# A change to a kernel

A Trainium2 kernel in raw Bass. Each change is traced through the code before it is run; then its result is given, and at the end why.

## The inputs

From the reference program:

~~~python
D_MODEL = 2048
BATCH = 1
SEQ = 512
DEPTH = 2
D_MIX = D_MODEL
SSD_WIDTH = D_MIX // 2
SSD_HEAD_DIM = 64
SSD_HEADS = SSD_WIDTH // SSD_HEAD_DIM
SSD_GROUPS = 2
SSD_STATE = 128
SSD_CONV = 4
SSD_CHUNK = 128
SSD_CONV_DIM = SSD_WIDTH + 2 * SSD_GROUPS * SSD_STATE
CFM_WIDTH = D_MIX // 4
CFM_KERNEL = 31
ATT_WIDTH = D_MIX // 4
ATT_HEAD_DIM = 64
ATT_V_DIM = 2 * ATT_HEAD_DIM
ATT_HEADS = ATT_WIDTH // ATT_V_DIM
Q_BLOCK = 128
ROPE_THETA = 10000.0
EPS = 1e-6
SPLIT_SIZES = (
    SSD_WIDTH,
    SSD_CONV_DIM,
    SSD_HEADS,
    CFM_WIDTH,
    CFM_WIDTH,
    CFM_WIDTH,
    ATT_HEADS * 2 * ATT_HEAD_DIM,
    ATT_HEADS * 2 * ATT_HEAD_DIM,
    ATT_HEADS * ATT_V_DIM,
    ATT_WIDTH,
)
D_IN = 6160
DEPTH_2 = 1
PLE_DIM = 256
ATT_HEADS_2 = 16
ATT_HD = 64
ATT_W = ATT_HEADS_2 * ATT_HD
ROT_DIM = ATT_HD // 4
ROPE_THETA_2 = 500000.0
DILATION_CFG = ((128, 1), (512, 4), (2048, 16))
HG_HEADS = 8
HG_DK = 128
HG_DV = 128
HG_W = HG_HEADS * HG_DV
HG_CHUNK = 64
def setup_inputs(seed=0):
    out = dict(first_inputs(seed))
    for name, value in second_inputs(seed + 1).items():
        if name != "x":
            out[name + "_2"] = value
    return out
def setup_inputs(seed=0):
    import zlib
    import numpy as np
    out = dict(_drawn_inputs(seed))
    spreads = {}
    factors = {'norm_w': 3.254,
     'ssd_conv_b': 3.446,
     'ssd_norm_w': 5.198,
     'cfm_conv_b': 8.0,
     'cfm_ln_w': 8.0,
     'cfm_ln_b': 8.0,
     'att_q_norm_w': 8.0,
     'att_k_norm_w': 8.0,
     'att_lambda_q1': 2.686,
     'att_lambda_k1': 4.326,
     'att_lambda_q2': 5.711,
     'att_lambda_k2': 8.0,
     'att_subln_w': 8.0,
     'lb_fwd_2': 64.0,
     'lb_bwd_2': 64.0,
     'ssd_d': 8.0,
     'g_pre_2': 5.572,
     'g_post_2': 8.0,
     'g_hg_2': 8.0,
     'g_ple_2': 7.817}
    for name, (base, spread) in spreads.items():
        noise = np.random.default_rng([zlib.crc32(name.encode()), seed]).standard_normal(out[name].shape)
        drawn = base * np.exp(spread * noise) if base else spread * noise
        out[name] = __import__('jax').numpy.asarray(drawn.astype(out[name].dtype))
    for name, factor in factors.items():
        out[name] = (out[name] * factor).astype(out[name].dtype)
    return out
~~~

## The kernel

This version passes the check below. Parts that the changes do not touch are left out, as marked.

~~~python
import math
from contextlib import ExitStack
import numpy as np
import concourse.bass as bass
from concourse import mybir
F32 = mybir.dt.float32
F32R = mybir.dt.float32r
I32 = mybir.dt.int32
ALU = mybir.AluOpType
ACT = mybir.ActivationFunctionType
AX = mybir.AxisListType
P = 128
T = 512
D = 2048
KT = D // P
NC = T // P
DEPTH = 2
EPS = 1e-6
SSD_W, SSD_H, SSD_HD = 1024, 16, 64
COL_XBC = SSD_W
# ... lines 21 to 29 left out
    at, out = 0, {}
# ... lines 31 to 39 left out
CON, NCON = _columns([("ident", P), ("ones", P), ("tri", P), ("pick", SSD_H)])
# ... lines 41 to 51 left out
    def inc(self, *event):
        self.value += self.step
        if event:
            self.when[event] = self.value
        return self.sem, self.step
    def mark(self, *event):
        self.when[event] = self.value
    def at(self, *event):
        return self.sem, self.when.get(event, 1)
    def now(self):
        return self.sem, self.value
# ... lines 63 to 65 left out
class Signals:
    def __init__(self, ctx, nc, when):
        def signal(name, step=1):
            return Signal(ctx.enter_context(nc.semaphore(f"s_{name}")), when.setdefault(name, {}), step)
        self.unit, self.pe, self.act, self.dve = signal("unit"), signal("pe"), signal("act"), signal("dve")
        self.hi, self.lo = signal("hi"), signal("lo")
        self.piece = [[signal(f"piece{b}{n}", 16) for n in range(PIECES)] for b in range(2)]
        self.half = [signal(f"half{n}", 16) for n in "qk"]
        self.raw = [signal(f"raw{b}", 16) for b in range(2)]
        self.con, self.con1, self.par, self.wd, self.pos, self.p = (signal(n, 16) for n in ("con", "con1", "par", "wd", "pos", "p"))
# ... lines 76 to 82 stand in the diff
    return [("k", l, h + 1), ("v", l, h + 1), ("q", l, h + 2) if h < 2 else ("az", l, 0)]
def band_after(i):
    return ([(n, 2, i + 1) for n in ("bq", "bk", "bv", "bg")] if i < 7
            else [(n, 2, 0) for n in ("hf", "hb", "hq", "hv")])
def rec_after(j):
    return ([(n, 2, j + 1) for n in ("hf", "hb", "hq", "hv")] if j < 7 else []) + [("hg", 2, j)]
def _numbered():
# ... lines 90 to 107 left out
    return {name: u for u, name in enumerate(names)}
UNIT = _numbered()
N_UNITS = len(UNIT)
FIRST = {l: [("bc", l, v) for v in range(4)] for l in range(DEPTH)}
FIRST[2] = [(n, 2, 0) for n in ("bq", "bk", "bv", "bg")]
UNSCALED = [name for names in FIRST.values() for name in names]
BY_DVE = frozenset(u for name, u in UNIT.items() if (name[0] == "wo" and name[1] < DEPTH) or name in UNSCALED)
def _banks():
    bank, last, held = {}, {}, {}
    for name, u in UNIT.items():
# ... lines 118 to 123 left out
        elif name in UNSCALED and FIRST[l].index(name) >= 2:
            b = {2: 4, 3: 2}[FIRST[l].index(name)]
        bank[u], last[u], held[b] = b, held.get(b), u
    return bank, last
BANK, LAST = _banks()
PAIRS = [(names[n], names[n + 1]) for names in FIRST.values() for n in (0, 2)]
PAIRS += [(("wo", l, KT - 2), ("wo", l, KT - 1)) for l in range(DEPTH)]
PAIRED = frozenset(UNIT[pair[0]] for pair in PAIRS)
# ... lines 132 to 137 stand in the diff
CS16 = [slice(k * P, (k + 1) * P) for k in range(KT)]
M31 = CFM_K - 1
CS = [slice(c * P, (c + 1) * P) for c in range(NC)]
SBUF_END = 229344
def par1(m, name, j=0, n=1):
    return m.par1[:, PAR1[name] + j:PAR1[name] + j + n]
def par2(m, name, j=0, n=1):
    return m.par2[:, PAR2[name] + j:PAR2[name] + j + n]
def gain(m, stage):
    return par1(m, "norm_w", 0, KT) if stage < DEPTH else par2(m, "g_pre", 0, KT)
# ... lines 148 to 155 left out
class Memory:
    def __init__(self, ctx, nc):
        self.nc, self.at = nc, (nc.sbuf_base + 31) // 32 * 32
        big = self.tile
        self.xT = big("xT", [P, KT, T])
        self.y = self.xT
# ... lines 162 to 165 left out
        self.con = big("con", [P, NCON])
        self.ident, self.ones, self.tri = (cols(self.con, CON, n, P) for n in ("ident", "ones", "tri"))
        self.pick = cols(self.con, CON, "pick", SSD_H)
        self.sumsq, self.newton = big("sumsq", [P, T]), big("newton", [P, T])
        self.raw_m = [big(f"raw{n}", [P, MARGIN + T]) for n in range(5)]
        self.raw = [r[:, MARGIN:] for r in self.raw_m]
        self.par1, self.par2 = big("par1", [P, NPAR1]), big("par2", [P, NPAR2])
# ... lines 173 to 175 left out
        self.bank = [ctx.enter_context(nc.psum_tensor(f"bank{b}", [P, T], F32)) for b in range(8)]
        self.base = self.at
        self.at = SBUF_END - 4 * NCON1
        self.con1 = big("con1", [P, NCON1])
        self.first, self.norm = First(self), Norm(self)
# ... lines 181 to 189 left out
        self.at += (size + 31) // 32 * 32
        return t
    def stage(self, prefix):
        self.at = self.base
# ... lines 194 to 202 stand in the diff
        self.y = t("y", [P, KT, T])
        self.rs, self.tmp, self.root = m.rs_ssd, m.raw[4], m.bank[6]
        self.end = m.at
class Ssd:
    def __init__(self, m):
# ... lines 208 to 216 left out
        m.at = m.norm.end
# ... lines 218 to 239 left out
        m.at = m.cfm.uc_end
        self.wT = [t(f"wT{b}", [P, NC, P]) for b in range(2)]
        m.at = m.cfm.end
# ... lines 243 to 251 left out
        self.sq = [m.bank[2 + b] for b in range(2)]
# ... lines 253 to 259 left out
        m.at = m.norm.end
# ... lines 261 to 263 left out
        self.con = t("con2", [P, NCON2])
# ... lines 265 to 276 left out
        m.at = m.band.low_end
        self.gx = t("gx", [P, 2, T])
        assert m.at <= m.norm.end
        m.at = m.norm.end
# ... lines 281 to 289 left out
class Last:
# ... lines 291 to 298 left out
        self.sq = [m.bank[4 + b] for b in range(2)]
# ... lines 300 to 305 left out
    def turned(self, j):
# ... lines 307 to 313 left out
def tensor_engine(nc, m, s):
    t, bank = nc.tensor, m.bank
# ... lines 316 to 321 left out
    def tiles(u, lo, hi):
        b = u % 2
        for k in range(lo, hi):
            if k % (KT // PIECES) == 0:
                t.wait_ge(*s.lo.at(u, k // (KT // PIECES)))
# ... lines 327 to 329 left out
        if hi == KT:
            mm.then_inc(*s.unit.inc(u))
        return mm
    def unit(name, part=0, parts=1):
        u, size = UNIT[name], KT // parts
        if part == 0:
            begin(u)
        tiles(u, part * size, part * size + size)
    def quarters(names, lo, hi):
        for k in range(lo, hi):
            unit(names[k // 4], k % 4, 4)
    def behind(names, stage, lo, hi, free=None):
        us = [UNIT[name] for name in names]
        if lo == 0:
            for u in us:
                begin(u)
        for k in range(lo, hi):
            if stage is not None:
                t.wait_ge(*dve.at("h_lo", stage, k))
            for u in us:
                mm = tiles(u, k, k + 1)
            if k < KT - 1 and (free is not None or k % 4 == 3):
                mm.then_inc(*pe.inc("free", free, k))
            if k < KT - 1 and k % 4 == 3:
# ... lines 354 to 375 stand in the diff
        mean_square("norm", stage)
        behind(FIRST[stage][0:2], ("raw", stage), 4, KT)
    def ssd(l):
# ... lines 379 to 384 stand in the diff
                                  start=(k == 0 and h is m.h_lo), stop=(k == KT - 4 and h is m.h_hi))
        mm.then_inc(*pe.inc("dt_parts", l))
        t.wait_ge(*dve.at("ms", "norm", l))
        behind(FIRST[l][2:4], None, 0, 2, l)
        t.wait_ge(*act.at("dt_parts", l))
        t.matmul(bank[3][0:SSD_H, :], m.pick, q.parts[:, :], start=True, stop=True).then_inc(*pe.inc("dt", l))
        behind(FIRST[l][2:4], None, 2, 4, l)
        t.wait_ge(*dve.at("lqk", l))
        t.matmul(bank[5][:, 0:2], m.ones[0:64, :], m.lqk[0:64, :], start=True, stop=True).then_inc(*pe.inc("lam", l))
        behind(FIRST[l][2:4], None, 4, KT, l)
        behind([("x", l, 0)], l, 0, KT)
# ... lines 396 to 399 left out
        for v, src in enumerate((q.s[4], q.s[6], q.s[7])):
            for c in range(NC):
                at = (v * NC + c) * SSD_H
                mm = t.transpose(bank[3][:, at:at + SSD_H], src[:, CS[c]], m.ident[0:SSD_H, 0:SSD_H])
        mm.then_inc(*pe.inc("tok", l))
        for g in range(2):
# ... lines 406 to 408 left out
            for c in range(NC):
                mm = t.transpose(bank[2][:, CS[c]], q.bcT[:, g, CS[c]], m.ident)
            mm.then_inc(*pe.inc("bt", l, g))
            t.wait_ge(*act.at("tok", l))
            for c in range(NC):
                mm = t.matmul(bank[3 + g][:, CS[c]], q.bcT[:, g, CS[c]], q.bcT[:, 2 + g, CS[c]], start=True, stop=True)
# ... lines 415 to 417 left out
        def turn(i, g):
            t.wait_ge(*dve.at("xs", l, i, g))
            for c in range(NC):
                mm = t.transpose(bank[2][:, CS[c]], q.xsT[:, CS[c]], m.ident)
            mm.then_inc(*pe.inc("xt", l, i, g))
# ... lines 423 to 502 left out
    def mean_of_head(l, h, n):
# ... lines 504 to 506 left out
        elif h == 0:
            t.wait_ge(*s.con1.at("con1"))
# ... lines 509 to 512 left out
        t.wait_ge(*act.at("sq", l, h, n))
# ... lines 514 to 520 left out
    def attention(l):
# ... lines 522 to 556 left out
        def freeing(name, part):
# ... lines 558 to 561 left out
            mm.then_inc(*pe.inc("read", l, part))
# ... lines 563 to 625 left out
    def banded():
        q = m.band
        t.wait_ge(*dve.at("ms", "norm", 2))
# ... lines 629 to 637 left out
        def scores(n):
# ... lines 639 to 642 left out
            for hh in range(2):
                r = slice(64 * hh, 64 * hh + 64)
                t.matmul(bank[4 + hh][:, :], q.qk[0][r, CS[qb]], q.qk[1][r, :], start=True, stop=True).then_inc(
# ... lines 646 to 686 left out
    def recurrent():
# ... lines 688 to 734 left out
        def freeing(name, part):
# ... lines 736 to 739 left out
            mm.then_inc(*pe.inc("read", 2, part))
# ... lines 741 to 793 left out
    def last():
# ... lines 795 to 805 left out
        def product(j):
# ... lines 807 to 817 left out
            for k in range(2):
                mm = t.matmul(bank[bk][:, :], q.w[j // 4 % 2][:, k, CS[j % 4]], q.pT[k], start=(k == 0), stop=(k == 1))
            mm.then_inc(*pe.inc("wpp", j))
        def turn_back(k):
            t.wait_ge(*(act.at("turned", "x", k - 2) if k >= 2 else act.at("e", 7 - 2 * k)))
            for c in range(NC):
                mm = t.transpose(bank[6 + k % 2][:, CS[c]], m.xT[:, k, CS[c]], m.ident)
            mm.then_inc(*pe.inc("turned", "x", k))
        def turn_gated(j):
            t.wait_ge(*act.at("gained", j))
            if j < 2:
                t.wait_ge(*act.at("turned", "x", KT - 2 + j))
            else:
                t.wait_ge(*act.at("turned", "z", j - 2))
            for c in range(NC):
                mm = t.transpose(bank[6 + j % 2][:, CS[c]], q.gained[j % 2][:, CS[c]], m.ident)
            mm.then_inc(*pe.inc("turned", "z", j))
        product(0)
        product(1)
        t.wait_ge(*dve.at("sumsq", 2, KT - 1))
        mean_square("post")
        for j in range(2, 8):
            product(j)
        for k in range(KT):
            behind((("pg", 2, 0), ("pg", 2, 1)), "post", k, k + 1)
# ... lines 843 to 848 left out
            unit(("pg", 2, j), 1, 2)
        turn_gated(KT - 2)
        t.wait_ge(*dve.at("sumsq", 3, KT - 1))
        for c in range(NC):
# ... lines 853 to 859 stand in the diff
        ssd(l)
        conformer(l)
        attention(l)
        out_product(l)
    norm(2)
# ... lines 865 to 867 left out
def scalar_engine(nc, io, m, s):
    a, bank = nc.scalar, m.bank
# ... lines 870 to 874 left out
    def evac(name, dst):
# ... lines 876 to 878 left out
        a.activation(dst, bank[BANK[u]][:, :], ACT.Copy).then_inc(*act.inc("evac", u))
# ... lines 880 to 883 left out
    def silu_parts(src, half, th, *name):
        a.wait_ge(*act.now())
        a.activation(half, src, ACT.Copy, scale=0.5).then_inc(*act.inc())
        a.wait_ge(*act.now())
        a.activation(th, src, ACT.Tanh, scale=0.5).then_inc(*act.inc("silu", *name))
    def keep_x(stage, j):
        if j % 4 == 3:
            at = slice(j - 3, j + 1)
            a.dma_start(io["xs"][at, :, :].rearrange("a p n -> p a n"), m.xT[:, at, :]).then_inc(*s.xs.inc("x", stage))
    def fetch_x(stage):
# ... lines 894 to 923 stand in the diff
        q = m.norm
        for j in range(lo, hi):
            a.wait_ge(*dve.at("y", stage, j))
            a.wait_ge(*(pe.at("free", stage, j) if j < KT - 1 else s.unit.at(UNIT[FIRST[stage][3]])))
            a.wait_ge(*act.now())
            a.activation(m.h_hi[:, j, :], q.y[:, j, :], ACT.Copy).then_inc(*act.inc("h_hi", stage, j))
    def ssd(l):
# ... lines 931 to 934 left out
        rstd(m.norm.rs[:, :], m.norm.tmp, "norm", l)
        a.wait_ge(*pe.at("dt_parts", l))
        a.wait_ge(*act.now())
        a.activation(q.parts[:, :], bank[3][:, :], ACT.Copy).then_inc(*act.inc("dt_parts", l))
        norm(l, 0, 4)
# ... lines 940 to 949 left out
        a.activation(dd[:, 0:1], m.par1[0:SSD_H, PAR1["a_log"]:PAR1["a_log"] + 1], ACT.Exp).then_inc(*act.inc("A", l))
        norm(l, 4, 8)
# ... lines 952 to 954 left out
        norm(l, 8, KT)
# ... lines 956 to 964 left out
        a.dma_start(io["acs"], cs).then_inc(*s.acs.inc(l))
# ... lines 966 to 970 left out
        a.activation(q.tok[:, :, :, :].rearrange("p a c h -> p (a c h)"), bank[3][:, 0:3 * NC * SSD_H],
                     ACT.Copy).then_inc(*act.inc("tok", l))
        for g in range(2):
            a.wait_ge(*pe.at("bt", l, g))
            a.wait_ge(*act.now())
            a.activation(q.btok[:, g, :, :], chunks(bank[2][:, :]), ACT.Copy).then_inc(*act.inc("btok", l, g))
        evac(("z", l, 4), m.raw[3])
        fence("decays", l)
        def load_decays(n):
            j = n // 2 + n % 2 * 4
            a.dma_start(q.abc[:, :, :], io["acs"][2 * j:2 * j + 2, :].partition_broadcast(P)).then_inc(*s.abc.inc(l, n))
# ... lines 982 to 986 left out
        def open_z(i, g):
            a.wait_ge(*dve.at("xs", l, i, g))
# ... lines 989 to 1011 left out
        def square_y(i, g):
# ... lines 1013 to 1016 left out
            a.activation(q.ysq[:, :], m.y[:, i + 4 * g, :], ACT.Square).then_inc(*act.inc("ysq", l, i, g))
# ... lines 1018 to 1046 left out
    def conformer(l):
        q = m.cfm
        fence("cfm", l)
        def gate(c):
# ... lines 1051 to 1056 left out
            a.activation(q.tmp[:, :], m.raw[0], ACT.Copy, scale=0.5).then_inc(*act.inc("gate", l, c))
# ... lines 1058 to 1074 left out
        a.activation(q.mu[:, :], bank[2][:, :], ACT.Copy, scale=1.0 / 512).then_inc(*act.inc("mu", l))
        sq = (q.th, q.tmp)
        for c in range(NT):
# ... lines 1078 to 1081 left out
            a.activation(sq[c % 2][:, :], q.uc[:, c, :], ACT.Square).then_inc(*act.inc("csq", l, c))
# ... lines 1083 to 1089 left out
        for p in range(2):
            a.wait_ge(*dve.at("divided", l, p))
            for c in (2 * p, 2 * p + 1):
                a.wait_ge(*act.now())
                a.activation(q.uc[:, c, :], q.uc[:, c, :], ACT.Identity, scale=par1(m, "ln_w", c),
                             bias=par1(m, "ln_b", c)).then_inc(*act.inc("affine", l, c))
# ... lines 1096 to 1100 left out
    def square(l, h, n):
        q = m.att
        if h:
            a.wait_ge(*dve.at("qk", l, h - 1, 1))
        a.wait_ge(*act.at("evac", UNIT["qk"[n], l, h]))
        a.wait_ge(*act.now())
        a.activation(q.tq[n][:, :], m.raw[n], ACT.Square).then_inc(*act.inc("sq", l, h, n))
# ... lines 1108 to 1116 left out
        for at in (0, 64):
            for dst, src in ((at, at + 32), (at + 32, at)):
                a.dma_start(q.tq[n][dst:dst + 32, :], q.uq[n][src:src + 32, :]).then_inc(*s.half[n].inc("att", l, h))
    def attention(l):
        q = m.att
        fence("att", l)
        def values_in(h):
            a.wait_ge(*pe.at("vt", l, h))
            a.wait_ge(*act.now())
            a.activation(q.vtok[:, :, :], chunks(bank[2 if h else 6][:, :]), ACT.Copy).then_inc(*act.inc("vtok", l, h))
# ... lines 1127 to 1139 left out
        def turn(h, qb):
# ... lines 1141 to 1143 left out
            a.activation(q.wT[b][:, 0:qb + 1, :], chunks((bank[3], bank[7])[b][:, 0:(qb + 1) * P]),
                         ACT.Copy).then_inc(*act.inc("wT", l, n))
        def output(h):
# ... lines 1147 to 1150 left out
            a.activation(q.t0[:, :], bank[6][:, :], ACT.Square).then_inc(*act.inc("osq", l, h))
            a.wait_ge(*act.now())
            a.activation(m.y[:, 12 + h, :], bank[6][:, :], ACT.Copy).then_inc(*act.inc("oT", l, h))
# ... lines 1154 to 1190 left out
        stage = ("out", l)
# ... lines 1192 to 1208 left out
    def out_product(l):
        fence("out", l)
        if l == 0:
            a.dma_start(m.par1[:, :], io["par1"][1, :, :]).then_inc(*s.par.inc(1))
            a.dma_start(m.ssd.wd[:, :, :], io["wdt"][1, :, :, :]).then_inc(*s.wd.inc(1))
        else:
            a.dma_start(m.band.con[:, :], io["con2"]).then_inc(*s.con.inc("con2"))
            a.dma_start(m.band.sc[0][0][:, :].bitcast(I32), io["pos"].rearrange("a t -> (a t)").partition_broadcast(P)).then_inc(
                *s.pos.inc("pos"))
        def square_x(j):
            a.wait_ge(*dve.at("evac", UNIT["wo", l, j]))
            if j >= 2:
                a.wait_ge(*dve.at("sumsq", l, j - 2))
            a.wait_ge(*act.now())
            a.activation(m.out.sq[j % 2][:, :], m.xT[:, j, :], ACT.Square).then_inc(*act.inc("xsq", l, j))
# ... lines 1224 to 1226 left out
        a.wait_ge(*(s.par.at(1) if l == 0 else s.par2.at(2)))
# ... lines 1228 to 1253 left out
    def banded():
# ... lines 1255 to 1269 left out
        a.activation(m.newton[:, 16:48], m.newton[:, 16:48], ACT.Exp).then_inc(*act.inc("lb_exp"))
# ... lines 1271 to 1282 left out
        def values_in(i):
            a.wait_ge(*pe.at("vt", 2, i))
            a.wait_ge(*act.now())
            a.activation(q.vtok[:, :, :], chunks(bank[7][:, :]), ACT.Copy).then_inc(*act.inc("vtok", 2, i))
# ... lines 1287 to 1296 left out
        def turn(n):
            for hh, ps in enumerate((bank[6], bank[3])):
                a.wait_ge(*pe.at("turn", 2, n, hh))
                a.wait_ge(*act.now())
                a.activation(q.wT[hh][:, :, CS[n % NC]], chunks(ps[:, :]), ACT.Copy).then_inc(*act.inc("wT", 2, n, hh))
# ... lines 1302 to 1327 left out
    def recurrent():
        q = m.rec
        fence("rec")
        a.dma_start(q.lev[:, :], io["con3"]).then_inc(*s.con.inc("con3"))
        def open_gate(j):
# ... lines 1333 to 1336 left out
            a.activation(m.sumsq[:, :], m.raw[4], ACT.Tanh, scale=0.5).then_inc(*act.inc("silu", "hg", j))
        def values_in(j):
            a.wait_ge(*pe.at("vt", 3, j))
            a.wait_ge(*act.now())
            a.activation(q.vtok[:, :, :], chunks(bank[2][:, :]), ACT.Copy).then_inc(*act.inc("vtok", 3, j))
# ... lines 1342 to 1358 left out
        def near(j):
            a.wait_ge(*dve.at("near", j))
            for x in range(0, P, 32):
                a.wait_ge(*act.now())
                a.activation(q.diag[x:x + 32, :, x:x + 32], q.near[x:x + 32, :].rearrange("p (c n) -> p c n", n=32),
                             ACT.Copy).then_inc(*act.inc("near", j))
        def far_small(j):
# ... lines 1366 to 1368 left out
            for n, (src, f1) in enumerate(((Q(0, 2), w[0]), (Q(0, 3), w[1]), (q.small[:, 1, :], w[0]), (Q(1, 0), w[2]),
                                           (Q(1, 1), w[3]), (q.small[:, 3, :], w[3]))):
                a.wait_ge(*act.now())
                a.activation(q.small[:, n, :], src, ACT.Copy, scale=f1).then_inc(*act.inc("q2", j))
# ... lines 1373 to 1379 left out
        def gather(j):
            a.wait_ge(*pe.at("level", j, 7))
            for c in range(NC):
                a.wait_ge(*act.now())
                a.activation(q.am[c], bank[3 + c][:, :], ACT.Copy).then_inc(*act.inc("am", j))
        def output(j):
            a.wait_ge(*pe.at("o", 3, j))
            a.wait_ge(*act.now())
            a.activation(m.y[:, 8 + j, :], bank[2][:, :], ACT.Copy).then_inc(*act.inc("oT", 3, j))
# ... lines 1389 to 1391 left out
            a.activation(q.th[0][:, :], m.y[:, 8 + j, :], ACT.Square).then_inc(*act.inc("osq", 3, j))
# ... lines 1393 to 1435 left out
        stage = ("out", 2)
# ... lines 1437 to 1457 left out
    def last():
        q = m.last
        fence("last")
        a.dma_start(q.pin, io["p"].rearrange("(c p) d -> p c d", p=P)).then_inc(*s.p.inc("p"))
        def load_wpp(n):
            a.dma_start(q.w[n % 2], io["wpp"][:, :, n * T:(n + 1) * T]).then_inc(*s.wpp[n % 2].inc(n))
        def root_table():
            a.activation(q.step[:, :], m.ones[:, 0:2 * NC], ACT.Abs_reciprocal_sqrt).then_inc(*act.inc())
        def keep_product(j):
# ... lines 1467 to 1470 left out
            a.activation(q.e[j], bank[product_bank(j)][:, :], ACT.Copy).then_inc(*act.inc("e", j))
        def post_hi(j):
            a.wait_ge(*dve.at("x", j))
            a.wait_ge(*act.now())
            a.activation(m.h_hi[:, j, :], m.xT[:, j, :], ACT.Copy).then_inc(*act.inc("h_hi", "post", j))
        def turned_x(j):
            a.wait_ge(*pe.at("turned", "x", j))
            a.wait_ge(*act.now())
            a.activation(m.xT[:, j, :], bank[6 + j % 2][:, :], ACT.Copy).then_inc(*act.inc("turned", "x", j))
        def turned_z(j):
            a.wait_ge(*pe.at("turned", "z", j))
            a.wait_ge(*act.now())
            a.activation(q.turned(j), chunks(bank[6 + j % 2][:, :]), ACT.Copy).then_inc(*act.inc("turned", "z", j))
        load_wpp(0)
        load_wpp(1)
        for j in range(KT):
            u = UNIT["wo", 2, j]
            if j == 8:
                for k in range(2):
                    a.wait_ge(*pe.at("pt", k))
                    a.wait_ge(*act.now())
                    a.activation(q.pT[k], bank[2 + k][:, :], ACT.Copy).then_inc(*act.inc("pT", k))
# ... lines 1493 to 1495 left out
            if j >= 2:
                a.wait_ge(*dve.at("sumsq", 2, j - 2))
            a.wait_ge(*act.now())
            a.activation(q.sq[j % 2][:, :], bank[BANK[u]][:, :], ACT.Square).then_inc(*act.inc("zsq", j))
            a.wait_ge(*act.now())
            a.activation(q.z[:, j, :], bank[BANK[u]][:, :], ACT.Copy, scale=par2(m, "g_post", j)).then_inc(*act.inc("evac", u))
# ... lines 1502 to 1525 left out
        for j in range(KT):
# ... lines 1527 to 1535 left out
            if j >= 2:
                a.wait_ge(*dve.at("sumsq", 3, j - 2))
            a.wait_ge(*act.now())
            a.activation(q.sq[b][:, :], q.e[j], ACT.Square).then_inc(*act.inc("psq", j))
            if j >= 2:
                a.wait_ge(*pe.at("turned", "z", j - 2))
            a.wait_ge(*act.now())
            a.activation(q.gained[b], q.e[j], ACT.Copy, scale=par2(m, "g_ple", j)).then_inc(*act.inc("gained", j))
        turned_z(KT - 3)
        root_table()
# ... lines 1546 to 1552 stand in the diff
        attention(l)
        out_product(l)
    banded()
    recurrent()
    last()
def vector_engine(nc, m, s):
    v, bank = nc.vector, m.bank
# ... lines 1560 to 1567 left out
    def rstd(dst, tmp, *name):
        v.wait_ge(*act.at("rs", *name))
        v.wait_ge(*dve.now())
        v.tensor_tensor(m.newton[:, :], dst, dst, ALU.mult).then_inc(*dve.inc())
        v.wait_ge(*dve.now())
        v.scalar_tensor_tensor(m.newton[:, :], m.newton[:, :], -0.5, tmp, ALU.mult, ALU.mult).then_inc(*dve.inc())
        v.wait_ge(*dve.now())
        v.scalar_tensor_tensor(dst, m.newton[:, :], 1.5, dst, ALU.add, ALU.mult).then_inc(*dve.inc("rstd", *name))
        v.wait_ge(*dve.now())
    def add_square(sq, *name):
        v.wait_ge(*dve.now())
        v.tensor_tensor(m.sumsq[:, :], m.sumsq[:, :], sq, ALU.add).then_inc(*dve.inc(*name))
    def zero_sumsq():
        v.wait_ge(*dve.now())
        v.memset(m.sumsq[:, :], 0.0).then_inc(*dve.inc())
# ... lines 1583 to 1591 left out
    def low_flat(stage, lo, hi, y=m.y, rounded=None):
        v.wait_ge(*act.at("h_hi", stage, lo if rounded is None else rounded))
        v.wait_ge(*dve.now())
        v.tensor_tensor(flat(m.h_lo[:, lo:hi, :]), flat(y[:, lo:hi, :]), flat(m.h_hi[:, lo:hi, :]).bitcast(F32), ALU.subtract).then_inc(
# ... lines 1596 to 1611 stand in the diff
        v.scalar_tensor_tensor(m.h_lo[:, j, :], m.xT[:, j, :], gain(m, stage)[:, j:j + 1], m.h_hi[:, j, :].bitcast(F32), ALU.mult,
                               ALU.subtract).then_inc(*dve.inc("h_lo", ("raw", stage), j))
    def root(stage):
        q = m.norm
        v.wait_ge(*pe.at("ms", "norm", stage))
        rstd_sum(q.tmp, bank[2][:, :], 1.0 / D, "norm", stage)
        v.wait_ge(*act.at("rs", "norm", stage))
        v.wait_ge(*dve.now())
        v.tensor_tensor(m.newton[:, :], q.rs[:, :], q.rs[:, :], ALU.mult).then_inc(*dve.inc())
        v.wait_ge(*dve.now())
        v.scalar_tensor_tensor(m.newton[:, :], m.newton[:, :], -0.5, q.tmp, ALU.mult, ALU.mult).then_inc(*dve.inc())
        v.wait_ge(*dve.now())
        v.scalar_tensor_tensor(q.root[:, :], m.newton[:, :], 1.5, q.rs[:, :], ALU.add, ALU.mult).then_inc(*dve.inc())
        v.scalar_tensor_tensor(q.rs[:, :], m.newton[:, :], 1.5, q.rs[:, :], ALU.add, ALU.mult).then_inc(
            *dve.inc("rstd", "norm", stage))
        v.wait_ge(*dve.now())
    def scaled_x(stage, lo, hi):
        q = m.norm
        for j in range(lo, hi):
            v.wait_ge(*dve.now())
            v.scalar_tensor_tensor(q.y[:, j, :], m.xT[:, j, :], gain(m, stage)[:, j:j + 1], q.root[:, :], ALU.mult,
                                   ALU.mult).then_inc(*dve.inc("y", stage, j))
    def scaled_units(stage, lo, hi):
        for n in range(lo, hi):
            u = UNIT[FIRST[stage][n]]
            v.wait_ge(*s.unit.at(u))
            v.wait_ge(*dve.now())
            v.tensor_tensor(m.raw[n], bank[BANK[u]][:, :], m.norm.rs[:, :], ALU.mult).then_inc(*dve.inc("evac", u))
    def lows(stage, lo, hi):
        for j in range(lo, hi, 4):
            low_flat(stage, j, j + 4, m.norm.y, j + 3)
    def ssd(l):
# ... lines 1644 to 1653 left out
        v.tensor_tensor(m.lqk[0:64, :], par1(m, "lq", 0, 2)[0:64, :], par1(m, "lk", 0, 2)[0:64, :], ALU.mult).then_inc(
# ... lines 1655 to 1670 left out
        v.tensor_tensor(u, bank[3][0:SSD_H, :], m.norm.rs[0:SSD_H, :], ALU.mult).then_inc(*dve.inc())
        v.wait_ge(*dve.now())
        v.tensor_scalar(u, u, m.par1[0:SSD_H, PAR1["dt_bias"]:PAR1["dt_bias"] + 1], None, ALU.add).then_inc(*dve.inc("dt_u", l))
# ... lines 1674 to 1718 left out
        for c in range(NC):
            v.wait_ge(*dve.now())
            v.tensor_tensor_scan(cs[:, CS[c]], w1[:, CS[c]], av[:, CS[c]], 0.0, ALU.mult, ALU.add).then_inc(
# ... lines 1722 to 1728 left out
        v.tensor_tensor(m.lam[:, 2:3], m.lam[:, 2:3], par1(m, "lam_init"), ALU.subtract).then_inc(*dve.inc())
        v.wait_ge(*dve.now())
        v.tensor_tensor(m.lam[:, 3:4], par1(m, "subln"), par1(m, "one_minus"), ALU.mult).then_inc(*dve.inc())
# ... lines 1732 to 1742 left out
        def convolve(i, g):
            j, x = i + 4 * g, 2 * g
            v.wait_ge(*act.at("evac", UNIT["x", l, j]))
            conv(m.raw_m[x], lambda k: par1(m, "conv_w", j * SSD_K + k), par1(m, "conv_b", j), i, g)
        def open_x(i, g):
            silu(q.xsT[:, :], q.half[:, :], q.th[:, :], "xs", l, i, g)
            dve.mark("xs", l, i, g)
        def tokens(i, g):
# ... lines 1751 to 1754 left out
            v.wait_ge(*pe.at("xt", l, i, g))
# ... lines 1756 to 1775 left out
                    v.wait_ge(*dve.now())
                    v.scalar_tensor_tensor(q.st[:, c, hs], q.st[:, c - 1, hs], q.tot[:, hh, c:c + 1],
                                           bank[3][:, c * P + 64 * hh:c * P + 64 * hh + 64], ALU.mult,
                                           ALU.add).then_inc(*dve.inc("st", l, i, g))
# ... lines 1780 to 1786 stand in the diff
                *dve.inc())
        def far(i, g):
            j = i + 4 * g
            v.wait_ge(*pe.at("off", l, i, g))
# ... lines 1791 to 1797 left out
        def square_y(i, g):
            v.wait_ge(*act.at("ysq", l, i, g))
            add_square(q.ysq[:, :], "ysum", l, i, g)
# ... lines 1801 to 1803 left out
        for n, at in enumerate(order):
# ... lines 1805 to 1819 left out
    def conformer(l):
# ... lines 1821 to 1856 left out
        sq = (q.th, q.tmp)
# ... lines 1858 to 1882 left out
    def unit_of_head(l, h, n):
# ... lines 1884 to 1886 left out
        v.scalar_tensor_tensor(q.uq[n][:, :], m.raw[n], par1(m, ("qn", "kn")[n]), q.tq[n][:, :], ALU.mult, ALU.mult).then_inc(
            *dve.inc("unit", l, h, n))
    def cosines(l, h, n):
        q = m.att
        if n == 0:
            v.wait_ge(*s.con1.at("con1"))
# ... lines 1893 to 1973 left out
        stage = ("out", l)
# ... lines 1975 to 1984 left out
    def out_product(l):
        fence("out", l)
        zero_sumsq()
        def add_x(j):
            u = UNIT["wo", l, j]
            v.wait_ge(*s.unit.at(u))
            if j % 4 == 0:
                v.wait_ge(*s.xr[j // 4].at(l))
            v.wait_ge(*dve.now())
            v.tensor_tensor(m.xT[:, j, :], bank[BANK[u]][:, :], m.xT[:, j, :], ALU.add).then_inc(*dve.inc("evac", u))
# ... lines 1995 to 1998 left out
        v.wait_ge(*(s.par.at(1) if l == 0 else s.par2.at(2)))
# ... lines 2000 to 2029 left out
        inc, exc = slice(1, P + 1), slice(0, P)
# ... lines 2031 to 2036 left out
    def banded():
# ... lines 2038 to 2066 left out
        v.wait_ge(*s.con.at("con2"))
# ... lines 2068 to 2077 left out
        for part in PI_PARTS:
            v.wait_ge(*dve.now())
            v.scalar_tensor_tensor(q.t0[:, :], q.t1[:, :], -part, q.t0[:, :], ALU.mult, ALU.add).then_inc(*dve.inc())
# ... lines 2081 to 2118 left out
        for i in range(8):
# ... lines 2120 to 2131 left out
            if i == 0:
                v.wait_ge(*s.xs.at("x", 2))
            v.wait_ge(*dve.now())
            v.tensor_tensor(m.y[:, i, :], bank[7][:, :], q.gz[:, :], ALU.mult).then_inc(*dve.inc("o", 2, i))
    def recurrent():
# ... lines 2137 to 2170 left out
        def blocks(j):
            v.wait_ge(*pe.at("level", j, 7))
            v.wait_ge(*s.con.at("con3"))
# ... lines 2174 to 2184 left out
        def finish(j):
# ... lines 2186 to 2188 left out
            v.scalar_tensor_tensor(y, y, par2(m, "g_hg"), q.th[0][:, :], ALU.mult, ALU.mult).then_inc(*dve.inc("o", 3, j))
# ... lines 2190 to 2220 left out
        stage = ("out", 2)
# ... lines 2222 to 2244 left out
    def last():
# ... lines 2246 to 2248 left out
        for j in range(KT):
            v.wait_ge(*act.at("zsq", j))
            add_square(q.sq[j % 2][:, :], "sumsq", 2, j)
# ... lines 2252 to 2254 left out
        for j in range(KT + 1):
            if j < KT:
# ... lines 2257 to 2259 left out
                if j % 4 == 0:
                    v.wait_ge(*s.xr[j // 4].at(2))
                v.wait_ge(*dve.now())
                v.tensor_tensor(m.xT[:, j, :], m.xT[:, j, :], q.z[:, j, :], ALU.add).then_inc(*dve.inc("x", j))
            if j:
                low("post", j - 1, m.xT[:, j - 1, :])
        v.wait_ge(*pe.at("ms", "post"))
        zero_sumsq()
        for j in range(KT):
# ... lines 2269 to 2273 left out
            add_square(q.sq[j % 2][:, :], "sumsq", 3, j)
# ... lines 2275 to 2282 left out
        v.scalar_tensor_tensor(q.root[:, :], q.step[:, :], 1.5, q.root[:, :], ALU.add, ALU.mult).then_inc(*dve.inc())
        v.wait_ge(*act.at("turned", "z", KT - 1))
        for c in range(NC):
            row, x = flat(q.z[:, 4 * c:4 * c + 4, :]), m.xT[:, :, CS[c]]
# ... lines 2287 to 2293 stand in the diff
        attention(l)
        out_product(l)
    banded()
    recurrent()
    last()
def pool_engine(nc, m, s):
    g = nc.gpsimd
    def split(u, n):
        b, part = u % 2, slice(n * PIECE, (n + 1) * PIECE)
        g.tensor_scalar(m.w_hi[b][:, part], m.w_raw[b][:, part], 1.0, 1.0, ALU.mult, ALU.mult).then_inc(*s.hi.inc(u, n))
        g.wait_ge(*s.hi.at(u, n))
        g.tensor_tensor(m.w_lo[b][:, part], m.w_raw[b][:, part], m.w_hi[b][:, part].bitcast(F32), ALU.subtract).then_inc(
            *s.lo.inc(u, n))
    for n in range(PIECES):
# ... lines 2308 to 2311 left out
    while u < N_UNITS:
# ... lines 2313 to 2316 left out
        for n in range(PIECES):
            if behind_pair and n < PIECES - 1:
                g.wait_ge(*s.pe.at("piece", u - 2, n))
            elif u - 1 in OUT_PAIR and n < PIECES - 1:
                g.wait_ge(*s.pe.at("read", OUT_PAIR[u - 1], n))
            elif n == 0 or behind_pair or u - 1 in OUT_PAIR:
                g.wait_ge(*s.unit.at(us[-1] - 2))
            for b in us:
# ... lines 2325 to 2336 stand in the diff
        nc.sync.dma_start(m.w_raw[b][:, :], io["wall"][u, :, :]).then_inc(*s.raw[b].inc(u))
    for c in range(NC):
        nc.sync.wait_ge(*s.dve.at("final", c))
        nc.sync.dma_start(io["out"][CS[c], :], flat(m.last.z[:, 4 * c:4 * c + 4, :])).then_inc(*s.out[c % 2].inc(c))
    for b in range(2):
        nc.sync.wait_ge(*s.out[b].now())
def build(nc, io, when):
    with ExitStack() as ctx:
        m, s = Memory(ctx, nc), Signals(ctx, nc, when)
        sync_engine(nc, io, m, s)
        pool_engine(nc, m, s)
        tensor_engine(nc, m, s)
        scalar_engine(nc, io, m, s)
        vector_engine(nc, m, s)
def _constants():
# ... lines 2352 to 2362 left out
    con = np.concatenate([eye, np.ones((P, P), f), tri, pick], 1)
    con1 = np.concatenate([blk, np.cos(ang), sign * np.sin(ang), causal], 1)
# ... lines 2365 to 2380 left out
    con2 = np.concatenate([band, inv2], 1)
# ... lines 2382 to 2385 left out
def _layout(a):
    f = np.float32
    parts = []
    for l in range(DEPTH):
        w = a["w_in"][l]
        seg = lambda at, n: _units(w[:, at:at + n])
        xs, z = seg(COL_XBC, 1024), seg(0, 1024)
# ... lines 2393 to 2412 left out
    wall = np.concatenate(parts, 0)
    wdt = np.zeros((DEPTH, P, KT, 32), f)
    for l in range(DEPTH):
        wdt[l, :, :, 0:SSD_H] = a["w_in"][l][:, COL_DT:COL_DT + SSD_H].reshape(KT, P, SSD_H).transpose(1, 0, 2)
    cols = lambda v: v.reshape(-1, P).T
    par1 = np.zeros((DEPTH, P, NPAR1), f)
    for l in range(DEPTH):
        def put(name, v):
            par1[l, :v.shape[0], PAR1[name]:PAR1[name] + v.shape[1]] = v
        put("norm_w", cols(a["norm_w"][l]))
        put("conv_w", a["ssd_conv_w"][l].reshape(SSD_K, N_CONV, P).transpose(2, 1, 0).reshape(P, -1))
# ... lines 2424 to 2426 left out
        put("cfm_w", a["cfm_conv_w"][l].reshape(CFM_K, 4, P).transpose(2, 1, 0).reshape(P, -1))
# ... lines 2428 to 2437 left out
        init = 0.8 - 0.6 * math.exp(-0.3 * l)
        put("lam_init", np.full((P, 1), init, f))
        put("one_minus", np.full((P, 1), 1.0 - init, f))
# ... lines 2441 to 2447 stand in the diff
    from concourse.bass_utils import run_bass_kernel_spmd as run
    a = {n: np.asarray(v) for n, v in inputs.items()}
    a["lbf"], a["lbb"] = a["lb_fwd_2"], a["lb_bwd_2"]
    arrays = {n: np.ascontiguousarray(v) for n, v in _layout(a).items()}
    def program(when):
        nc = bacc.Bacc("TRN2", target_bir_lowering=False, num_devices=1, dynamic_dma_scratch_size=1024)
        io = {n: nc.dram_tensor(f"in_{n}", v.shape, mybir.dt.from_np(v.dtype), kind="ExternalInput").ap()
              for n, v in arrays.items()}
        io["out"] = nc.dram_tensor("out", (T, D), F32, kind="ExternalOutput").ap()
        io["xs"] = nc.dram_tensor("x_scratch", (KT, P, T), F32).ap()
        io["acs"] = nc.dram_tensor("acs_scratch", (SSD_H, T), F32).ap()
        build(nc, io, when)
# ... lines 2460 to 2464 left out
    return r.results[0]["out"].reshape(1, T, D)
~~~

## The check

Each version is built for the chip and then run in the instruction-level simulator with its race detector on. The run must end, and the outputs must be finite and agree with the reference within bounds. A version can fail by a data race, a semaphore race, a deadlock, NaN or inf, wrong values, a read of memory that it has not written, or a refusal by the build. The simulator fills memory that was never written with NaN and refuses most reads of bytes that still belong to an earlier tile.

## Change 1, to the kernel above

~~~diff
--- before.py
+++ after.py
@@ -76,7 +76,8 @@
         self.par2 = signal("par2", 16)
         self.acs, self.abc, self.xs = (signal(n, 16) for n in ("acs", "abc", "xs"))
         self.wpp, self.out = ([signal(f"{n}{b}", 16) for b in range(2)] for n in ("wpp", "out"))
-        self.x, self.xr = ([signal(f"{n}{b}", 16) for b in range(4)] for n in ("x", "xr"))
+        self.x = [signal(f"x{b}", 16) for b in range(len(X_PARTS))]
+        self.xr = [signal(f"xr{b}", 16) for b in range(4)]
 def att_after(l, h):
     if h == 3:
         return [("az", l, 1), ("az", l, 2), ("az", l, 3)]
@@ -132,6 +133,8 @@
 OUT_PAIR = {UNIT["wo", l, 0]: l for l in range(DEPTH + 1)}
 HALVES = (64, 32, 16, 8, 4, 2, 1, 0)
 MARGIN = SSD_K - 1
+X_PARTS = ((0, 1), (1, 2), (2, 4), (4, 8), (8, 12), (12, 16))
+X_FIRST = {lo: b for b, (lo, hi) in enumerate(X_PARTS)}
 NT = 4
 PIECES = 4
 PIECE = KT * P // PIECES
@@ -194,9 +197,7 @@
         return lambda name, shape=(P, T), dt=F32: self.tile(f"{prefix}_{name}", list(shape), dt)
 class First:
     def __init__(self, m):
-        t = m.stage("first")
-        self.xin = [t(f"xin{b}", [P, NC, 4 * P]) for b in range(4)]
-        self.sq = [m.bank[6 + b] for b in range(2)]
+        self.sq = [m.bank[b] for b in (4, 5, 6, 7)]
 class Norm:
     def __init__(self, m):
         t = m.stage("norm")
@@ -354,22 +355,8 @@
                 pe.mark("piece", us[0], k // 4)
     def mean_square(*name):
         t.matmul(bank[2][:, :], m.ones, m.sumsq[:, :], start=True, stop=True).then_inc(*pe.inc("ms", *name))
-    def turn_x():
-        t.wait_ge(*s.con.at("con"))
-        for n in range(KT + 2):
-            if n < KT:
-                b = n // 4
-                if n % 4 == 0:
-                    t.wait_ge(*s.x[b].at("x"))
-                if b:
-                    t.wait_ge(*act.at("turned", n - 4))
-                for c in range(NC):
-                    mm = t.transpose(bank[2 + n % 4][:, CS[c]], m.first.xin[b][:, c, CS[n % 4]], m.ident)
-                mm.then_inc(*pe.inc("xt", n))
-            if n >= 2:
-                behind(FIRST[0][0:2], ("raw", 0), n - 2, n - 1)
-        t.wait_ge(*dve.at("sumsq", "x", KT - 1))
-        mean_square("norm", 0)
+    def first_pair():
+        behind(FIRST[0][0:2], ("raw", 0), 0, KT)
     def norm(stage):
         behind(FIRST[stage][0:2], ("raw", stage), 0, 4)
         t.wait_ge(*dve.at("sumsq", stage - 1, KT - 1))
@@ -379,6 +366,10 @@
         q = m.ssd
         t.wait_ge(*s.wd.at(l))
         for k in range(0, KT, 4):
+            if l == 0 and k == 8:
+                t.wait_ge(*s.con.at("con"))
+                t.wait_ge(*dve.at("sumsq", "x", KT - 1))
+                mean_square("norm", 0)
             for h in (m.h_lo, m.h_hi):
                 for c in range(4):
                     mm = t.matmul(bank[3][32 * c:32 * c + 32, :], q.wd[:, k + c, :], h[:, k + c, :].bitcast(F32),
@@ -853,7 +844,7 @@
             mm = t.matmul(bank[2][:, 2 * c:2 * c + 2], m.sumsq[:, CS[c]], m.ones[:, 0:2], start=True, stop=True)
         mm.then_inc(*pe.inc("ms", "ple"))
         turn_gated(KT - 1)
-    turn_x()
+    first_pair()
     for l in range(DEPTH):
         if l:
             norm(l)
@@ -894,30 +885,37 @@
         for n in range(4):
             at = slice(4 * n, 4 * n + 4)
             a.wait_ge(*dve.at("h_lo", ("out", stage), 4 * n + 3))
-            a.dma_start(m.xT[:, at, :], io["xs"][at, :, :].rearrange("a p n -> p a n")).then_inc(*s.xr[n].inc(stage))
+            kept = io["x"] if stage == 0 else io["xs"]
+            a.dma_start(m.xT[:, at, :], kept[at, :, :].rearrange("a p n -> p a n")).then_inc(*s.xr[n].inc(stage))
     def round_y(stage, lo, hi):
         a.wait_ge(*act.now())
         a.activation(flat(m.h_hi[:, lo:hi, :]), flat(m.y[:, lo:hi, :]), ACT.Copy).then_inc(*act.inc("h_hi", stage, lo))
     def raw_hi(stage, j, src):
         a.wait_ge(*act.now())
         a.activation(m.h_hi[:, j, :], src, ACT.Copy, scale=gain(m, stage)[:, j:j + 1]).then_inc(*act.inc("h_hi", ("raw", stage), j))
-    def turn_x():
-        a.dma_start(m.con[:, :], io["con"]).then_inc(*s.con.inc("con"))
+    def first_pair():
+        q = m.first
         a.dma_start(m.par1[:, :], io["par1"][0, :, :]).then_inc(*s.par.inc(0))
+        a.wait_ge(*dve.at("zeroed"))
+        a.activation(m.newton[:, 0:1], m.sumsq[:, 0:1], ACT.Square).then_inc(*act.inc())
         a.wait_ge(*s.par.at(0))
+        def square(n):
+            if n >= 4:
+                a.wait_ge(*dve.at("sumsq", "x", n - 4))
+            a.wait_ge(*act.now())
+            a.activation(q.sq[n % 4][:, :], m.xT[:, n, :], ACT.Square).then_inc(*act.inc("squared", n))
         for n in range(KT):
-            a.wait_ge(*pe.at("xt", n))
-            a.wait_ge(*act.now())
-            a.activation(m.xT[:, n, :], bank[2 + n % 4][:, :], ACT.Copy).then_inc(*act.inc("x", n))
-            raw_hi(0, n, bank[2 + n % 4][:, :])
-            if n >= 2:
-                a.wait_ge(*dve.at("sumsq", "x", n - 2))
-            a.wait_ge(*act.now())
-            a.activation(m.first.sq[n % 2][:, :], bank[2 + n % 4][:, :], ACT.Square).then_inc(*act.inc("turned", n))
-            if n == 4:
+            if n in X_FIRST:
+                a.wait_ge(*s.x[X_FIRST[n]].at("x"))
+            raw_hi(0, n, m.xT[:, n, :])
+            if n == 2:
+                a.dma_start(m.con[:, :], io["con"]).then_inc(*s.con.inc("con"))
+            if n == 6:
                 a.dma_start(m.ssd.wd[:, :, :], io["wdt"][0, :, :, :]).then_inc(*s.wd.inc(0))
-        for n in range(KT):
-            keep_x(0, n)
+            if n % 2:
+                square(n // 2)
+        for n in range(KT // 2, KT):
+            square(n)
         a.dma_start(m.con1[:, :], io["con1"]).then_inc(*s.con1.inc("con1"))
         a.dma_start(m.par2[:, :], io["par2"]).then_inc(*s.par2.inc(2))
     def norm(stage, lo, hi):
@@ -1546,7 +1544,7 @@
         rstd(q.root[:, :], q.sums[:, :], "ple")
         turned_z(KT - 2)
         turned_z(KT - 1)
-    turn_x()
+    first_pair()
     for l in range(DEPTH):
         ssd(l)
         conformer(l)
@@ -1596,16 +1594,22 @@
             *dve.inc("h_lo", stage, lo))
         for j in range(lo, hi):
             dve.mark("h_lo", stage, j)
-    def turn_x():
+    def first_pair():
+        q = m.first
+        v.memset(m.sumsq[:, :], 0.0).then_inc(*dve.inc("zeroed"))
         for n in range(5):
             v.wait_ge(*dve.now())
             v.memset(m.raw_m[n][:, 0:MARGIN], 0.0).then_inc(*dve.inc())
-        zero_sumsq()
         v.wait_ge(*s.par.at(0))
+        def square(n):
+            v.wait_ge(*act.at("squared", n))
+            add_square(q.sq[n % 4][:, :], "sumsq", "x", n)
         for n in range(KT):
             raw_low(0, n)
-            v.wait_ge(*act.at("turned", n))
-            add_square(m.first.sq[n % 2][:, :], "sumsq", "x", n)
+            if n % 2:
+                square(n // 2)
+        for n in range(KT // 2, KT):
+            square(n)
     def raw_low(stage, j):
         v.wait_ge(*act.at("h_hi", ("raw", stage), j))
         v.wait_ge(*dve.now())
@@ -1780,7 +1784,7 @@
         def near(i, g):
             j = i + 4 * g
             v.wait_ge(*pe.at("diag", l, i, g))
-            if 2 * i + g == 0:
+            if 2 * i + g == 0 and l:
                 v.wait_ge(*s.xs.at("x", l))
             v.wait_ge(*dve.now())
             v.scalar_tensor_tensor(m.y[:, j, :], q.xsT[:, :], par1(m, "d", j), bank[5][:, :], ALU.mult, ALU.add).then_inc(
@@ -2287,7 +2291,7 @@
             v.wait_ge(*dve.now())
             v.scalar_tensor_tensor(chunks(row), chunks(row), q.root[:, 2 * c:2 * c + 1], x, ALU.mult, ALU.add).then_inc(
                 *dve.inc("final", c))
-    turn_x()
+    first_pair()
     for l in range(DEPTH):
         ssd(l)
         conformer(l)
@@ -2325,12 +2329,22 @@
                 split(b, n)
         u += len(us)
 def sync_engine(nc, io, m, s):
-    for n in range(PIECES):
-        part = io["x"][:, n * 4 * P:(n + 1) * 4 * P].rearrange("(c p) d -> p c d", p=P)
-        nc.sync.dma_start(m.first.xin[n][:, :, :], part).then_inc(*s.x[n].inc("x"))
+    def x_part(b):
+        lo, hi = X_PARTS[b]
+        nc.sync.dma_start(m.xT[:, lo:hi, :], io["x"][lo:hi, :, :].rearrange("a p n -> p a n")).then_inc(*s.x[b].inc("x"))
+    def pieces(n):
         for u in range(2):
             at = slice(n * PIECE, (n + 1) * PIECE)
             nc.sync.dma_start(m.w_raw[u][:, at], io["wall"][u, :, at]).then_inc(*s.piece[u][n].inc("w"))
+    x_part(0)
+    pieces(0)
+    for b in (1, 2, 3):
+        x_part(b)
+    pieces(1)
+    x_part(4)
+    pieces(2)
+    x_part(5)
+    pieces(3)
     for u in range(2, N_UNITS):
         b = u % 2
         nc.sync.wait_ge(*s.lo.at(u - 2, PIECES - 1))
@@ -2441,7 +2455,7 @@
     par2 = np.concatenate([cols(a[n][0]) for n in ("g_pre_2", "g_post_2", "g_ple_2", "g_hg_2")] +
                           [a[n].reshape(2, 8, P).transpose(2, 0, 1).reshape(P, 16) for n in ("lbf", "lbb")], 1)
     con, con1, con2, con3 = _constants()
-    return {"x": a["x"][0], "wall": wall, "wdt": wdt, "par1": par1, "par2": par2, "con": con, "con1": con1, "con2": con2, "con3": con3,
+    return {"x": a["x"][0].T.reshape(KT, P, T), "wall": wall, "wdt": wdt, "par1": par1, "par2": par2, "con": con, "con1": con1, "con2": con2, "con3": con3,
             "pos": a["positions_2"], "p": a["p_2"][0, 0], "wpp": a["w_pp_2"][0].reshape(2, P, D).transpose(1, 0, 2)}
 def kernel(**inputs):
     import concourse.bacc as bacc
~~~

### Trace

1. Hunks in order.
- Signals: `self.x` grows from four to six semaphores; `xr` stays at four.
- Constants: `X_PARTS`, `X_FIRST`.
- `First`: four `xin` tiles and the `m.stage("first")` call go; `sq` becomes banks 4, 5, 6, 7.
- PE: `turn_x` becomes `first_pair`; its transposes, `xt` increments and waits on `con` and `x` go. The wait on `con` and `mean_square("norm", 0)` move into the dt loop of `ssd(0)` at k=8.
- ACT: `fetch_x(0)` reads `io["x"]`; a tiny Square into `m.newton`; `raw_hi` from `m.xT`; squares into four banks; `keep_x(0, n)` goes.
- DVE: `sumsq` memset comes first, with event `zeroed`; squares lag; the `xs` wait in `near` is skipped for l=0.
- Sync: x is loaded straight into `m.xT` in six parts, interleaved with weight pieces.
- Host: x is transposed to (KT, P, T).

2. Layout. `a["x"][0]` is (512, 2048); `.T.reshape(KT, P, T)` puts x[t, 128k+p] at [k, p, t]. The old transpose put feature 128k+p on partition p of `xT[:, k, :]`, the same place. `np.ascontiguousarray` is applied to each array, and the DRAM tensor takes its shape from the array. `x_part(0)` moves [128, 1, 512] to `m.xT[:, 0:1, :]`; part 5 moves blocks 12..15. The six parts cover 0..15 once. Partitions are dim 0 on the SBUF side, as the Trainium skill's SBUF page requires.

3. Does every reader of `xT` follow its load? ACT at n=0, 1, 2, 4, 8, 12 waits `s.x[X_FIRST[n]].at("x")`; each semaphore carries one DMA, so the wait is for the full 16, which the DMA page says means all data landed. At n=3 part (2, 4) was already waited for on ACT. `square(n // 2)` at n=15 reads block 7, loaded before n=4. DVE's `raw_low` waits for `h_hi` of block j, incremented by the ACT instruction that came after the x wait. So DVE is ordered behind the DMA through ACT.

4. Does the square ring deadlock or overrun? ACT: n=1 runs square 0, n=3 square 1, n=7 square 3, with no DVE wait. At n=9 square 4 waits for `sumsq x 0`; DVE gives that after `raw_low(0,0)`, `raw_low(0,1)` and `squared 0`, all earlier on ACT. At n=15 square 7 waits for sumsq 3, which DVE gives after `raw_low(0,7)`. The tail: square 15 waits for sumsq 11, needing `squared 11`. No cycle. Square n+4 rewrites bank 4+n%4 only after sumsq n is done, so ACT and DVE never meet in one bank. The first write of each bank precedes DVE's read by the `squared` wait. Each add has one PSUM input and one SBUF input, legal on VectorE.

5. Do banks 4..7 meet a PE write? The `FIRST[0][0:2]` banks are on left-out lines, but the passing code ran them beside transposes in 2..5 and squares in 6 and 7, which leaves only 0 and 1 free of those overlaps. `FIRST[0][2]` uses bank 4 and `FIRST[0][3]` bank 2, both begun after `t.wait_ge(*dve.at("ms", "norm", l))`. That event comes from DVE after `pe.at("ms", "norm", 0)`, and PE issued that product after `sumsq x 15`. All square traffic is over by then. Bank 5's lambda product comes later still. DVE's own `root` in bank 6 follows the same chain. Closed by the `ms` wait.

6. Moving `mean_square` into the dt loop: it writes bank 2, the dt products accumulate in bank 3, and `first_mm` clears only its own bank, so the open groups survive. It does not assign `mm`, so `dt_parts` still rides on the last dt product. `m.ones` needs `con`: ACT starts that DMA at n=2 and PE waits for it just before. Earlier PE work is `behind` and dt at k=0 and 4, with operands `w`, `h` and `wd`; none of those comes from `con`. `con2` raises the same semaphore only in layer 1's `out_product`, so it cannot satisfy the first wait.

7. Can PE's wait at k=8 stall? It needs ACT and DVE to finish `first_pair`. ACT there waits for `zeroed`, `par`, x and sumsq; DVE for `par`, `h_hi` and `squared`. Neither waits for PE. `s.wd` starts at n=6 without any PE event. No cycle exists.

8. `first_pair` on PE is one call with lo=0, hi=16. `begin` runs once, k=15 gives hi=KT and `unit` increments, and the `free`/`piece` marks land at k=3, 7, 11, as one-k calls gave before. `h_lo` is waited for at each k, and `h_hi` precedes `h_lo` through DVE. The dt loop afterwards therefore reads finished blocks.

9. The new Square reads `sumsq[:, 0:1]` after `dve.at("zeroed")`, so it reads zeros. DVE's next write of `sumsq` waits for `squared 0`, several `act.now()` steps later. DVE writes `newton` in `root` only after a later ACT event, `rs`. Both hazards are ordered.

10. What did the dropped `keep_x(0)` protect? Its DMAs read `xT` before `near` overwrote `m.y`, which is `xT`. With no such DMA, the remaining readers before layer 0's first y write are `raw_hi` and the squares on ACT, and `raw_low` and `scaled_x` on DVE. DVE has waited for `squared 15` and runs `near` later with `dve.now()`. The x DMA writes are ordered through ACT too.

11. Is any wait on `("x", 0)` left? `at` falls back to 1 for a missing event, which would hang or race. The printed waits are `near`, now under `and l`, and the one in `banded` for stage 2. For l=1 the value is renumbered by the recording pass. Whether left-out lines hold another such wait cannot be seen.

12. `fetch_x(0)` now reads `io["x"][at, :, :]`, shape (4, 128, 512), the same rearrangement as `xs`, never written by the kernel. Stage 1 still reads `xs`, whose write `near` at l=1 waits for. The write of `xs` in layer 0's end no longer has an earlier reader to respect.

13. Space and names: `First` no longer sets `m.at`, but `Norm` calls `m.stage("norm")`, which resets it to `m.base`. SBUF use only shrinks. `wd` starts at n=6, where no `xin` can be under it. The nested `square` in ACT shadows the outer one only inside `first_pair`. `raw_low` is defined before the call at the bottom. No printed line still uses `xin` or `xt` with one index.

14. Weighing: no printed line yields a fault. The riskiest new access is layer 0's write of `m.y` over `xT` without the `xs` wait; DVE's `v.wait_ge(*act.at("squared", n))` up to n=15 closes it, with the `ms` wait closing the square banks. Remaining doubt lies in left-out lines. The forecast is a pass.

Verdict before the run: it passes the check (chance of passing: 90 in 100).

### Result

The version passed the check. It also gave the right result on a Trainium2 chip.

## Why change 1 passed

A near version deadlocked:

~~~text
DeadlockException: Deadlock detected!
simulate(): machine quiescent with 48 timeline(s) still parked — deadlock:
  core 0 I-193: parked on SemWait { wait: SyncWait { sync_type: semaphore, id: 105, ant_name: Some("s_lo"), wait_mode: sem_ge_imm, wait_value: Some(15), wait_reg: None }, receive_overhead_ns: 0 }
  core 0 I-19565: parked on SemWait { wait: SyncWait { sync_type: semaphore, id: 103, ant_name: Some("s_dve"), wait_mode: sem_ge_imm, wait_value: Some(21), wait_reg: None }, receive_overhead_ns: 4 }
[cut]
~~~

From that version to this one:

~~~diff
--- before.py
+++ after.py
@@ -900,4 +900,9 @@
         a.activation(m.newton[:, 0:1], m.sumsq[:, 0:1], ACT.Square).then_inc(*act.inc())
         a.wait_ge(*s.par.at(0))
+        def square(n):
+            if n >= 4:
+                a.wait_ge(*dve.at("sumsq", "x", n - 4))
+            a.wait_ge(*act.now())
+            a.activation(q.sq[n % 4][:, :], m.xT[:, n, :], ACT.Square).then_inc(*act.inc("squared", n))
         for n in range(KT):
             if n in X_FIRST:
@@ -908,8 +913,8 @@
             if n == 6:
                 a.dma_start(m.ssd.wd[:, :, :], io["wdt"][0, :, :, :]).then_inc(*s.wd.inc(0))
-            if n >= 4:
-                a.wait_ge(*dve.at("sumsq", "x", n - 4))
-            a.wait_ge(*act.now())
-            a.activation(q.sq[n % 4][:, :], m.xT[:, n, :], ACT.Square).then_inc(*act.inc("squared", n))
+            if n % 2:
+                square(n // 2)
+        for n in range(KT // 2, KT):
+            square(n)
         a.dma_start(m.con1[:, :], io["con1"]).then_inc(*s.con1.inc("con1"))
         a.dma_start(m.par2[:, :], io["par2"]).then_inc(*s.par2.inc(2))
~~~

The place where it could most easily have broken is the ring of four square banks between ScalarE and VectorE. For k below 8 VectorE adds square k only at n = 2k+1, after `raw_low(0, n)`, and that waits for `h_hi` of block n. From square 4 on, ScalarE may write square n only after `a.wait_ge(*dve.at("sumsq", "x", n - 4))`.

In the near version ScalarE squared block n inside trip n. At n=8 it waited for sumsq 4. VectorE gives that in trip 9, after `raw_low(0, 9)`, which needs `h_hi` 9; ScalarE issues that one only in trip 9. Each waits for the other.

The message agrees. On VectorE's semaphore, `zeroed` is 1 and the five margin memsets bring it to 6. Sumsq 0, 1, 2, 3 are then 9, 12, 15, 18, and sumsq 4 is 21, the value in `s_dve` ... `wait_value: Some(21)`. The `s_lo` wait for 15 is likely downstream.

Here `if n % 2:` with `square(n // 2)` keeps ScalarE at VectorE's pace: square 4 falls at n=9 and needs sumsq 0, and square 7 at n=15 needs sumsq 3, given in trip 7. The deciding rule comes from the code: each engine meets its waits in its own program order.

The trace in hindsight. The forecast was right. Step 4 decided it: it ran the ring on both engines, found square 4 at n=9 waiting for sumsq 0 and square 7 at n=15 for sumsq 3, and the tail's square 15 for sumsq 11; all recount correctly. It is on this ring that the near version stopped, at n=8.



Step 5 inferred banks 0 and 1 for the first pair, since the lines that assign them are left out. Step 11 left open another wait on `("x", 0)` and relied on an unseen recording pass for the numbering. The run settles that neither stalls or races in the simulator; the chip's right result shows no harm there.

To carry over. When two engines share a ring of buffers and one also feeds the other through a second event, run both loops trip by trip: if the producer takes one ring step per trip and the consumer one per two trips, find the first trip whose free-slot wait needs an event that the producer issues only later.
